# A change to a kernel

A Trainium2 kernel in raw Bass. Each change is traced through the code before it is run; then its result is given, and at the end why.

## The inputs

From the reference program:

~~~python
D_MODEL = 1024
BATCH = 1
SEQ = 512
DEPTH = 2
HEAD_DIM = 64
NSA_Q_HEADS = 6
NSA_KV_HEADS = 2
NSA_HPG = NSA_Q_HEADS // NSA_KV_HEADS
NSA_WIDTH = NSA_Q_HEADS * HEAD_DIM
N_BRANCH = 3
NSA_KV_COLS = N_BRANCH * 2 * NSA_KV_HEADS * HEAD_DIM
CMP_BLOCK = 32
CMP_STRIDE = 16
CMP_HIDDEN = 64
SEL_BLOCK = 64
SEL_TOP_N = 16
WINDOW = 512
FORCE_SCORE = 1.0e4
GLA_HEADS = 6
GLA_DK = 32
GLA_DV = 64
GLA_WIDTH = GLA_HEADS * GLA_DV
GLA_GATE_RANK = 16
GLA_GATE_NORM = 16.0
GLA_CHUNK = 64
POOL_WINDOWS = (2, 4, 8, 16)
POOL_GROUPS = 4
POOL_GROUP = 64
POOL_WIDTH = POOL_GROUPS * POOL_GROUP
MIX_WIDTH = NSA_WIDTH + GLA_WIDTH + POOL_WIDTH
SPLIT_SIZES = (NSA_WIDTH, NSA_KV_COLS, NSA_Q_HEADS * N_BRANCH,
               GLA_HEADS * GLA_DK, GLA_HEADS * GLA_DK, GLA_WIDTH, GLA_GATE_RANK, GLA_WIDTH,
               POOL_WIDTH)
P_IN = sum(SPLIT_SIZES)
D_FF = 4 * D_MODEL
ROPE_THETA = 500000.0
ROPE_DIM = HEAD_DIM // 4
Q_BLOCK = 128
SEL_Q_BLOCK = 32
LN_EPS = 1e-5
NA_QC = 16
def setup_inputs(seed=0):
    out = dict(first_inputs(seed))
    for name, value in second_inputs(seed + 1).items():
        if name != "x":
            out[name + "_2"] = value
    return out
def setup_inputs(seed=0):
    import zlib
    import numpy as np
    out = dict(_drawn_inputs(seed))
    spreads = {}
    factors = {'cmp_pos': 8.815,
     'gla_w_gate2': 2.931,
     'gla_b_gate': 8.0,
     'gla_norm_g': 22.282,
     'pool_scale': 25.904,
     'b_sink_2': 8.0}
    for name, (base, spread) in spreads.items():
        noise = np.random.default_rng([zlib.crc32(name.encode()), seed]).standard_normal(out[name].shape)
        drawn = base * np.exp(spread * noise) if base else spread * noise
        out[name] = __import__('jax').numpy.asarray(drawn.astype(out[name].dtype))
    for name, factor in factors.items():
        out[name] = (out[name] * factor).astype(out[name].dtype)
    return out
~~~

## The kernel

This version passes the check below. Parts that the changes do not touch are left out, as marked.

~~~python
from contextlib import ExitStack, contextmanager
import numpy as np
import concourse.bass as bass
from concourse import mybir
F32 = mybir.dt.float32
F32R = mybir.dt.float32r
ALU = mybir.AluOpType
ACT = mybir.ActivationFunctionType
AX = mybir.AxisListType
P = 128
S = 512
D = 1024
DC = D // P
QT = S // P
UNIT = 1024
DEPTH = 2
ALPHA = (2 * DEPTH) ** 0.25
LN_EPS, RMS_EPS = 1e-5, 1e-6
FF2C = 2816 // P
HD = 64
N_CMP = 31
BIG_NEG = -1.0e30
FLOOR = -1.0e20
Q0, KC, VC, KS, KW, VS, VW, GV, GQ, GQX, GK, GKX, GO, PU = 0, 3, 4, 5, 6, 7, 8, 9, 12, 13, 14, 15, 16, 19
N_PROJ = 21
GLR_ROW, GATE_ROW = 64, 96
SM_W1, SM_POS, SM_W2, SM_G2, SM_PW = 0, 4096, 4160, 4288, 4480
SM_W = 4608
V_LN = 0
V_RMS = 64
V_BG, V_NG, V_PS, V_SINK = 192, 196, 202, 206
V_N = 222
T_COS, T_SIN, T_ICNT, T_RESET, T_CAUS, T_CMP, T_GLA, T_B64 = (
    0, 512, 1024, 2048, 2560, 3072, 3200, 3328)
T_N = 3456
A_COS, A_SIN, A_M0, A_M1 = 0, 512, 1024, 3072
A_N = 3328
B_COS, B_SIN, B_M = 0, 512, 1024
B_N = 1408
SWAP = [*range(8, 16), *range(8), *range(16, 32)]
A_TILES, A_QK, A_PART, A_NEED = 9, 6, 3, 36
B_TILES, B_PART = ("k0", "v0", "q0", "q1", "k1", "q2", "q3", "v1", "q4", "q5", "q6", "q7"), 4
ORDER = (GQX, GK, GKX, GQ, KC, GV, GV + 1, GV + 2, VC, GO, GO + 1, GO + 2, PU, PU + 1, KS, KW,
         Q0, VS, VW, Q0 + 1, Q0 + 2)
ROPED = {4: KC, 14: KS, 15: KW, 16: Q0, 19: Q0 + 1, 20: Q0 + 2}
SPARE = {KC: Q0 + 1, KS: Q0 + 2, KW: Q0 + 1, Q0: KC, Q0 + 1: VC, Q0 + 2: KC}
MIXED = (3, 4, 5, 6, 7, 0, 1, 2)
N_PART = 6
PART_ORDER = ([(m, j) for m in range(2) for j in range(5)] + [(m, 5) for m in range(2)]
              + [(m, j) for m in range(2, DC) for j in range(N_PART)])
LAST = 6
PLACED = {
# ... lines 53 to 60 stand in the diff
    101: [("read_copy", 0)], 103: [("read_sq", 0)], 106: [("read_norm", 0)], 109: [("read_out", 0)],
    110: [("read", 1)], 112: [("silu", 1)], 114: [("read_copy", 1)], 116: [("read_sq", 1)], 119: [("read_norm", 1)],
    122: [("read_out", 1)], 123: [("read", 2)], 125: [("silu", 2)], 127: [("read_copy", 2)], 129: [("read_sq", 2)],
    132: [("read_norm", 2)], 135: [("read_out", 2)], 138: [("pools", 0)], 144: [("scores", 0)],
    147: [("values_in", 0)], 149: [("exps", (0, i)) for i in range(5)], 150: [("scores", 1)], 153: [("norm", 0)],
    155: [("values_in", 1)]}
LOWERED = {9: (0, 1, 2), 10: (3, 4, 5), 11: (6,)}
TILES4 = dict(tile=4, used0=1, used1=1, used4=1, used5=1)
def banks_first(i):
    return (0, 1, 4)[i] if i < 3 else (i + 1) % 2
def banks_gated(i):
    return (0, 1, 4, 5, 6, 0, 1, 4)[i] if i < 8 else (5, 0, 1, 4)[i % 4]
def banks_mixer(i):
    return (0, 1, 4, 5, 7)[i] if i < 5 else (i + 1) % 2
def banks_embed(i):
    return (5, 0, 1, 4, 6, 5, 0, 1)[i]
EMB_BANKS = ((6, 7, 5, 0), (1, 4, 6, 7))
def together(width, lag=None):
    order = []
    for k in range(DC + (lag or 0)):
        if k < DC:
            order += [(t, k) for t in range(width)]
        if lag is not None and k >= lag:
            order.append((width, k - lag))
    return order
BY_ONE, BY_TWO, BY_THREE, GATED = together(1), together(2), together(3, 2), together(3, 4)
AFTER_NORM, AFTER_EMBED = (0, 1, 0), (1, 1, 0, 1, 0)
SECTIONS = [N_PROJ + DC, 8 * DC] * DEPTH
for mixer_units in (40, 20):
    SECTIONS += [2 * FF2C + 3 * DC, mixer_units, 2 * FF2C + 3 * DC, 2 + DC]
APART = [sum(SECTIONS[:i]) + 1 for i, n in enumerate(SECTIONS) if n != N_PROJ + DC]
BEHIND_LN = sum(SECTIONS[:2 * DEPTH]) + 1
def in_ring(n):
    return n - sum(u < n for u in APART)
def woven(n_tiles, part, turned, order, parts=None):
    at, due = 0, []
    n = yield
    while True:
        out_ = []
        for _ in range(n):
            if at < n_tiles * 8 + 8 * part:
                out_.append(("dense", at))
                at += 1
                for d in [d for d, when in due if when == at]:
                    out_.append(("turn", d))
                if at <= n_tiles * 8:
                    m, kc = order[at - 1] if at <= len(order) else divmod(at - 1, 8)
                    if kc == 7:
                        out_.append(("unit", m))
                        if turned(m):
                            due.append((m, at + (12 if at <= len(order) else 3)))
                else:
                    b = at - n_tiles * 8
                    if b % 8 == 0:
                        out_.append(("unit", n_tiles + b // 8 - 1))
                    m, last = parts[b - 1] if parts else divmod(b - 1, part)
                    if last == part - 1:
                        out_.append(("part", m))
        n = yield out_
def plan_n(order):
    dense = woven(N_PROJ, N_PART, lambda d: False, order, PART_ORDER)
    next(dense)
    at = moved = 0
    def take(n):
        nonlocal at, moved
        if at >= N_PROJ * 8 and moved < 5:
            yield "mixed", moved
            moved += 1
            if moved <= 2:
                return
        for _ in range(n):
            if at == N_PROJ * 8 and not moved:
                return
            while at >= N_PROJ * 8 and moved < min(at - N_PROJ * 8 + 2, 5):
                yield "mixed", moved
                moved += 1
            yield from dense.send(1)
            at += 1
            yield from PLACED.get(at, ())
    yield from take(156)
# ... lines 141 to 279 left out
def build(nc, stream, x_t, p_t, small, vecs, tab1, tab_a, tab_b, consts, out):
    n_units = stream.shape[0]
    with ExitStack() as ctx:
# ... lines 283 to 436 left out
        def gv_t(rows, t, head):
            return proj[rows, GV + head // 2, t * P + head % 2 * HD:t * P + head % 2 * HD + HD]
# ... lines 439 to 671 left out
        def _(pe):
# ... lines 673 to 820 left out
            def inside(t):
                ts = slice(t * P, t * P + P)
                for hh in range(6):
                    r = slice(hh % 4 * 32, hh % 4 * 32 + 32)
                    mm = pe.matmul(bank[(2, 3, 6, 7)[hh % 4]][:, hh // 4 * P:hh // 4 * P + P],
                                   gt[1][r, hh // 4, ts], proj[r, (GQ, GQX)[hh // 4], ts],
                                   start=True, stop=True, skip_group_check=True)
                mm.then_inc(am_done, 1)
            def gla_out(cc):
                heads = [(bank[2 + e][rows(e), :], 2 * cc + e) for e in range(2)]
                for t in range(QT):
# ... lines 832 to 834 left out
                    for n in (2 * t, 2 * t + 1):
                        for dst, hh in heads:
                            r = slice(hh % 4 * 32, hh % 4 * 32 + 32)
                            mm = pe.matmul(dst[:, n * 64:n * 64 + 64], st_gla[r, n, hh // 4, :],
                                           proj[r, (GQ, GQX)[hh // 4], n * 64:n * 64 + 64],
# ... lines 840 to 845 left out
            def gate_in():
                evicted(0)
                c.wait(g2_in, 16)
                for i, (a, b) in enumerate(((0, 128), (128, 192))):
                    pe.matmul(bank[6 + i][0:b - a, :], sm[GLR_ROW:GLR_ROW + 16, SM_G2 + a:SM_G2 + b],
                              proj[GLR_ROW:GLR_ROW + 16, GQX, :], start=True, stop=True).then_inc(z_done, 1)
            def flip(ch):
                evicted(ORDER.index(ch))
                if ch == GK:
                    c.wait(gla_kend)
                w = 64 if ch == GKX else P
                turn([[(lambda b, i=i: b[:, i * w:i * w + w], proj[0:w, ch, i * P:i * P + P]) for i in range(QT)]], (4,))
            def compress(kind):
# ... lines 859 to 986 left out
            for layer in range(DEPTH):
# ... lines 988 to 990 left out
                for stage, k in plan_n(order):
# ... lines 992 to 995 left out
                    elif stage == "flip":
                        flip(k)
                    elif stage == "compress":
                        compress(k)
# ... lines 1000 to 1241 left out
        def _(act):
# ... lines 1243 to 1348 left out
            for layer in range(DEPTH):
# ... lines 1350 to 1390 left out
                for stage, k in plan_n(BY_TWO if layer else BY_ONE):
# ... lines 1392 to 1404 left out
                    elif stage == "flip":
                        c.tick("turn")
                    elif stage == "sigmoid" and k == 0:
# ... lines 1408 to 1664 left out
        def _(dve):
# ... lines 1666 to 1806 left out
            def decay(i):
                settled()
                w, qc, kc = ((128, GQ, GK), (64, GQX, GKX))[i]
# ... lines 1810 to 1817 left out
            def end(i):
                w, kc = ((128, GK), (64, GKX))[i]
# ... lines 1820 to 1941 left out
            def turned_chunk(ch, banks=(4,)):
                three = lambda b: b[:, :].rearrange("p (t d) -> p t d", t=QT)
                kt_ = gt[2][:, :, :].rearrange("p a s -> p (a s)")[:, 0:QT * 192].rearrange("p (t d) -> p t d", t=QT)
                turned_into(*{
                    GK: (kt_[:, :, 0:128], three),
                    GKX: (kt_[:, :, 128:192], lambda b: b[:, 0:256].rearrange("p (t d) -> p t d", t=QT)),
                    GQX: (gate_c[:, :, :], lambda b: three(b)[:, :, GATE_ROW:GATE_ROW + 18]),
# ... lines 1949 to 1961 left out
            for layer in range(DEPTH):
                c.start(banks_first)
                for stage, k in plan_n(BY_TWO if layer else BY_ONE):
# ... lines 1965 to 1992 left out
                    elif stage == "flip":
# ... lines 1994 to 2002 left out
                    elif stage == "sigmoid" and k == 1:
# ... lines 2004 to 2446 left out
~~~

## The check

Each version is built for the chip and then run in the instruction-level simulator with its race detector on. The run must end, and the outputs must be finite and agree with the reference within bounds. A version can fail by a data race, a semaphore race, a deadlock, NaN or inf, wrong values, a read of memory that it has not written, or a refusal by the build. The simulator fills memory that was never written with NaN and refuses most reads of bytes that still belong to an earlier tile. The race detector takes semaphore waits and drains, with what follows from them, as order. Queue order serves between TensorE's matmuls and transposes, except in the row-tile case below; on another engine it does not order a compute instruction's write after an earlier compute instruction's read, whatever the distance. It also counts as data races, when nothing orders them, two engines on one PSUM bank and 32-partition quadrant, reads included; two matmuls from different row tiles of one tiling mode into one bank and quadrant; and two Pool instructions in which different Q7 cores both read or both write the same 16 partitions, the cores being counted from each operand's start partition. A wait on an engine's compute instruction covers its earlier compute instructions. Most reads of SBUF or PSUM bytes last written under another tensor's name are refused, padding included.

## Change 1, to the kernel above

~~~diff
--- before.py
+++ after.py
@@ -53,8 +53,8 @@
     18: [("gate_in", 0)], 20: [("gate_log", 0)], 24: [("gate_log", 1)], 25: [("gate_sum", 0)], 29: [("gate_sum", 1)],
     30: [("grow", 0)], 34: [("grow", 1)], 37: [("decay", 0)], 41: [("end_exp", 0)],
     49: [("decay", 1), ("end", 0)], 51: [("flip", GV), ("window", KC)], 52: [("end_exp", 1)], 54: [("end", 1)],
-    56: [("flip", GK)], 57: [("compress", 0)], 58: [("flip", GKX)], 60: [("flip", GV + 1)],
-    62: [("flip", GQX)], 64: [("sigmoid", 0)],
+    58: [("flip", GV + 1)], 60: [("compress", 0)], 62: [("flip", GK)], 63: [("flip", GKX)],
+    64: [("flip", GQX)], 66: [("sigmoid", 0)],
     67: [("flip", GV + 2), ("sigmoid", 1)], 71: [("states", 0)], 76: [("window", VC)], 79: [("compress", 1)],
     83: [("inside", 0)], 86: [("inside", 1)], 88: [("hidden", 0)], 89: [("inside", 2)], 91: [("hidden", 1)],
     92: [("inside", 3)], 96: [("hidden", 2)], 97: [("read", 0), ("silu", 0)], 100: [("hidden", 3)],
~~~

### Trace

1. The diff has one hunk, in the table `PLACED`.
 - `flip GK` moves 56→62, `flip GV + 1` 60→58, `compress 0` 57→60, `flip GKX` 58→63, `flip GQX` 62→64, `sigmoid 0` 64→66.
 - It touches PSUM bank 4 (through `turn`), `gt[2]`, `gate_c`, `proj` chunks GV+1, GK, GKX and GQX, and the order in which counters advance. No shape, pool or semaphore is new.

2. Do the engines still agree on one order? PE runs `for stage, k in plan_n(order)`. ACT and DVE run `plan_n(BY_TWO if layer else BY_ONE)`. All read the same `PLACED`, so the new sequence GV, window KC, GV+1, compress 0, GK, GKX, GQX, sigmoid 0, GV+2, sigmoid 1 reaches all three. ACT's `elif stage == "flip": c.tick("turn")` counts flips in that same order. The printed mirror counter cannot slip.

3. Does the earlier GV+1 flip wait on an eviction that comes later? `ORDER.index(GV + 1)` is 6. A unit is emitted after its eighth dense step, so unit 6 appears at `at` = 56 and the flip follows at 58. With BY_TWO only the first 16 steps are interleaved; from 17 on `divmod(at - 1, 8)` applies, so step 56 gives (6, 7). `evicted(6)` therefore names work that every queue holds ahead of the flip. At 64, `take` yields the dense step, then unit 7, then flip GQX, which needs only `evicted(0)`. GV+2 needs unit 7, emitted at 64, and stays at 67. No cycle arises from these.

4. `evicted` is called with 5, 6, 1, 2, 0, 7. Could a descending argument matter? The earlier order was 5, 1, 2, 6, 0, 7, also with descents; an eviction already reached leaves nothing further to wait for. The body of `evicted` is left out.

5. Is GK read only after its end scaling? `if ch == GK: c.wait(gla_kend)` stays inside the flip. `end 0` is at 49 and `end 1` at 54, both queued before 62. GKX has no such wait, so it needs GK in front of it on PE. The new places 62 and 63 keep that, and one TensorE queue carries both. GQX at 64 also follows, so the wait still covers DVE's `decay 1` at 49, which touches GQX.

6. Bank 4 is shared by every flip: `turn(..., (4,))` against DVE's `turned_chunk(ch, banks=(4,))`. GK, GKX and GQX now come at 62, 63 and 64 with little dense work between. Can a flip overwrite unread PSUM? The Trainium skill warns that a PE write beside an engine read of the same bank and quadrant collides, so `turn` must wait for the previous evacuation. Its body is left out; flips at any spacing use the same helper and the same counted stage. Spacing is timing, and a semaphore count does not depend on it. `banks_first(2)` = 4 is the only dense use here: unit 2 ends at 24, and flip GV at 51 already precedes all moved flips.

7. Do the destinations meet another user? GK and GKX go to disjoint columns 0:128 and 128:192 of each 192-wide block of `gt[2]`, 768 elements in all. Their next named consumer, `states 0`, is at 71, after both. Writing later moves them further from earlier users of `gt[2]`. GV+1 is written before `states`, its first later stage. `inside` reads `gt[1]`, not `gt[2]`.

8. `gate_c` is filled by flip GQX at 64; `sigmoid 0` on ACT is at 66 and `sigmoid 1` on DVE at 67. Producer, first stage and second stage keep their order. `sigmoid 0` still precedes flip GV+2, so ACT's tick count at the sigmoid is the same: GV, GV+1, GK, GKX, GQX, five turns before and after the change.

9. `compress 0` now precedes GK, so the `gla_kend` wait no longer stands before it on PE. Did it lean on that wait, for window KC or for a bank's earlier reader? `window KC` at 51 remains queued before 60. `compress 1` at 79 follows window VC at 76 with no GK flip between, so the same function has to order a window without that wait. The bodies and banks of `compress` and `window` are left out, so this stays the residual doubt; no printed line shows a dependence.

10. Weighing: every printed producer-consumer order survives, eviction targets precede their flips, and the turn count at each sigmoid is unchanged. The riskiest new access is GKX's unguarded read at 63, closed by `c.wait(gla_kend)` in the GK flip at 62. An unseen bank or window order in `compress 0` could show as a data race. The forecast is a pass.

Verdict before the run: it passes the check (chance of passing: 79 in 100).

### Result

The version passed the check. It also gave the right result on a Trainium2 chip.

## Why change 1 passed

A near version read memory that it had not written, or went out of bounds:

~~~text
RuntimeError: Attempt to read data for sbuf tensor gate_c_99 (id: 56) accessed memory that's uninitialized
~~~

From that version to this one:

~~~diff
--- before.py
+++ after.py
@@ -54,6 +54,6 @@
     30: [("grow", 0)], 34: [("grow", 1)], 37: [("decay", 0)], 41: [("end_exp", 0)],
     49: [("decay", 1), ("end", 0)], 51: [("flip", GV), ("window", KC)], 52: [("end_exp", 1)], 54: [("end", 1)],
-    58: [("flip", GV + 1)], 60: [("compress", 0)], 62: [("flip", GK)], 63: [("flip", GKX)], 64: [("sigmoid", 0)],
-    65: [("flip", GQX)],
+    58: [("flip", GV + 1)], 60: [("compress", 0)], 62: [("flip", GK)], 63: [("flip", GKX)],
+    64: [("flip", GQX)], 66: [("sigmoid", 0)],
     67: [("flip", GV + 2), ("sigmoid", 1)], 71: [("states", 0)], 76: [("window", VC)], 79: [("compress", 1)],
     83: [("inside", 0)], 86: [("inside", 1)], 88: [("hidden", 0)], 89: [("inside", 2)], 91: [("hidden", 1)],
~~~

The easiest break was `gate_c` between its fill and the sigmoid. DVE's `turned_chunk` sends flip GQX to `gate_c[:, :, :]`, taking columns `GATE_ROW:GATE_ROW + 18` from bank 4. The change moves this flip from 62 to 64. The line that keeps order is `64: [("flip", GQX)], 66: [("sigmoid", 0)]`: all three engines walk the same `PLACED`, so ACT has ticked five turns (GV, GV+1, GK, GKX, GQX) when it reaches sigmoid 0, as before the change.

The near version had `64: [("sigmoid", 0)]` ahead of `65: [("flip", GQX)]`, four turns at the sigmoid. Its run stopped with "sbuf tensor gate_c_99 ... uninitialized". The message names the tensor but not the reader. The body of sigmoid 0 on ACT is left out, but it is the only placed stage that stands before flip GQX in one version and after it in the other. The two versions differ only in those entries. The rule comes from the code and the message: the flip that writes `gate_c` must stand before the stage that first reads it, because the tick count follows the table.

The rest also holds on the printed lines: flip GV+1 at 58 follows unit 6 at 56, and GKX follows GK and its `c.wait(gla_kend)`.

The trace in hindsight. The forecast was right. Step 8 decided it: it put flip GQX at 64, sigmoid 0 at 66, with five turns before the sigmoid both before and after the change, the very order the near version broke. Step 10 ranked GKX's read as riskiest instead, though the near run shows the `gate_c` order as the tight one. Steps 4, 6 and 9 rested on the left-out bodies of `evicted`, `turn`, `compress` and `window`; step 8 on the left-out sigmoid body. The simulator pass settles for this version the doubt in step 9 about `compress 0` without the `gla_kend` wait before it, and the chip gave the right result.

To carry over. When stages move in a table that several engines walk and count in step, check that each buffer's filling stage still stands before the first stage that reads it, and recount the turns at that reader.
